# A change to a kernel

A Trainium2 kernel in raw Bass. Each change is traced through the code before it is run; then its result is given, and at the end why.

## The inputs

From the reference program:

~~~python
D_MODEL = 1024
BATCH = 1
SEQ = 512
DEPTH = 2
GRID_W = 64
CTX_LEN = 256
Q_BLOCK = 128
EPS = 1e-6
ROPE_BASE = 10000.0
H_A = 8
Q_LORA = 384
KV_LORA = 256
NOPE_A = 64
ROPE_A = 32
V_A = 64
H_B = 4
DH_B = 64
V_B = 2 * DH_B
D_FF = 2816
CONV_W = 3
QKV_B = H_B * 2 * DH_B
IN_W = Q_LORA + KV_LORA + ROPE_A + 3 * QKV_B + 2 * D_MODEL
N_EVEN = (DEPTH + 1) // 2
N_ODD = DEPTH // 2
POOL_WINDOWS = (2, 4, 8, 16)
POOL_GROUPS = 4
POOL_WIDTH = D_MODEL // 2
POOL_GDIM = POOL_WIDTH // POOL_GROUPS
SGU_GROUPS = 4
SGU_WIDTH = D_MODEL // 2
SGU_GDIM = SGU_WIDTH // SGU_GROUPS
SGU_CHUNK = 128
EVEN_IN = POOL_WIDTH + 2 * SGU_WIDTH
EVEN_MIX = POOL_WIDTH + SGU_WIDTH
NSA_HEADS = 8
NSA_KV_GROUPS = 2
NSA_HPG = NSA_HEADS // NSA_KV_GROUPS
NSA_HEAD_DIM = 64
NSA_WIDTH = NSA_HEADS * NSA_HEAD_DIM
NSA_KV_WIDTH = NSA_KV_GROUPS * NSA_HEAD_DIM
CMP_BLOCK = 32
CMP_STRIDE = 16
CMP_HIDDEN = 128
SEL_BLOCK = 64
SEL_TOPK = 16
WINDOW = 512
FORCE_SCORE = 1.0e4
ROPE_THETA = 500000.0
def setup_inputs(seed=0):
    out = dict(first_inputs(seed))
    for name, value in second_inputs(seed + 1).items():
        if name != "x":
            out[name + "_2"] = value
    return out
def setup_inputs(seed=0):
    import zlib
    import numpy as np
    out = dict(_drawn_inputs(seed))
    spreads = {}
    factors = {'g_mix': 8.0,
     'g_ffn': 3.745,
     'g_q': 8.0,
     'g_kv': 8.0,
     'lam_q1': 7.201,
     'lam_k1': 8.0,
     'lam_q2': 6.692,
     'lam_k2': 7.873,
     'g_sub': 8.0,
     'conv_b': 8.0,
     'ev_sgu_ln_b_2': 6.504,
     'od_cmp_k_pos_2': 8.0}
    for name, (base, spread) in spreads.items():
        noise = np.random.default_rng([zlib.crc32(name.encode()), seed]).standard_normal(out[name].shape)
        drawn = base * np.exp(spread * noise) if base else spread * noise
        out[name] = __import__('jax').numpy.asarray(drawn.astype(out[name].dtype))
    for name, factor in factors.items():
        out[name] = (out[name] * factor).astype(out[name].dtype)
    return out
~~~

## The kernel

This version passes the check below. Parts that the changes do not touch are left out, as marked.

~~~python
import itertools
import math
from contextlib import ExitStack
import numpy as np
from concourse import mybir
P = 128
D = 1024
DC = D // P
N_LAT, N_CTX = 512, 256
N_TOK = N_LAT + N_CTX
CTX, LAT = (0, N_CTX), (N_CTX, N_TOK)
DEPTH = 2
GRID_W = 64
EPS = 1e-6
H_A, NOPE_A, ROPE_A, V_A = 8, 64, 32, 64
# ... lines 16 to 97 left out
    for _ in range(LAYERS[name]):
# ... lines 99 to 133 left out
    def wait_ge(self, signal, *key):
        if signal.known is None:
            return
        self.wait_count(signal.sem, signal.name, signal.known[key] * signal.step)
# ... lines 138 to 143 left out
        self.name, self.views, self.signals = name, views, signals
# ... lines 145 to 159 left out
    def back(self, key, signal, *event):
        self.given[key] = signal.name, event
        return signal(*event)
# ... lines 163 to 172 left out
        self.arena, self.at, self.end = arena, start, end
# ... lines 174 to 213 left out
HEADS = [("A", h) for h in range(H_A)] + [("B", h) for h in range(H_B)]
def pairs_of(streams):
    out = []
    for n, (kind, h) in enumerate(HEADS):
        for s in streams:
            for q0 in range(s[0], s[1], 2 * P):
                keys = N_TOK if s == LAT else N_CTX
                out.append(dict(n=n, kind=kind, h=h, s=s, q0=q0, keys=keys, chunks=keys // (2 * P), i=len(out)))
    return out
# ... lines 223 to 229 left out
def head_items(layer, engine):
    streams = [LAT] if layer == DEPTH - 1 else [LAT, CTX]
    pairs = pairs_of(streams)
# ... lines 233 to 235 left out
    def pieces(n):
        kind, h = HEADS[n]
# ... lines 238 to 253 left out
        steps[-2].append(("prepare",))
        return steps
    plan = [dict(scores=[], pieces=[]) for _ in slots]
    start, at = [], 0
    for p in pairs:
        for a in range(2):
            t = 2 * p["i"] + a
            if p["i"] == 0:
                start.append(("scores", t))
                continue
            at = max(at, first[p["i"]] - 3 + a)
            plan[at]["scores"].append(("scores", t))
    scored = {t: x for x, slot in enumerate(plan) for _, t in slot["scores"]}
    for n in range(1, len(HEADS)):
        steps = pieces(n)
        lo = scored.get(2 * per_head * (n - 1) - 1, -1) + 1 if n > 1 else 0
        hi = scored[2 * per_head * n] - 1
        for i, step in enumerate(steps):
            plan[lo + i * (hi - lo) // len(steps)]["pieces"].append(step)
    gates = [[] for _ in slots]
    second_kind = first[H_A * per_head]
    for x, of_chunk in zip(GATE_AT[len(streams)], EARLY):
        for y, key in zip(x, [(m, s, g) for m, s, g in early_gates(streams) if m == of_chunk]):
            gates[second_kind + y].append(("gate",) + key)
        gates[second_kind + x[-1]].append(("prepare",))
    out = []
    for i, step in enumerate(pieces(0)):
        if i == len(streams):
            out += [("v_a", t) for t in range(N_TOK // P)]
# ... lines 283 to 289 stand in the diff
        out.append(("values", i, c))
        if c == p["chunks"] - 1 and p["kind"] == "B":
            ob.setdefault("ob_square", []).append((x, i))
# ... lines 293 to 297 left out
    for x, (i, c) in enumerate(slots):
        scores = plan[x]["scores"]
        if engine != "act":
            out += scores[0:1]
        out.append(("turn", i, c))
        out += late
        late = []
        of_norm(x, "ob_sum")
        values.append((i, c))
        if len(values) > 2:
            of_values(x, *values.pop(0))
# ... lines 309 to 315 stand in the diff
        for step in plan[x]["pieces"]:
            out += step
            late += [("late",) + y for y in step if y[0] in ("a_q", "a_k")]
        out += scores[1:]
        of_norm(x, "ob_norm")
        of_norm(x, "ob_square")
    out += late
    for x, y in enumerate(values, len(slots)):
        of_values(x, *y)
        of_norm(x, "ob_square")
    for what in ("ob_sum", "ob_root", "ob_norm"):
        of_norm(len(slots) + len(values), what)
    return out
def build(nc, dram, out, book):
    with ExitStack() as ctx:
        n_stat = 6
# ... lines 332 to 347 left out
        arena = ctx.enter_context(nc.sbuf_tensor("arena", [P, arena_n], F32))
# ... lines 349 to 358 left out
        pe, act, dve, pool, sp = (Queue() for _ in range(5))
        banks = buffers("bank", [psum[:, b * BANK:(b + 1) * BANK] for b in range(8)])
# ... lines 361 to 365 left out
        product = signal("product")
        turned = signal("turned")
        copied = signal("copied")
# ... lines 369 to 374 left out
        exped = signal("exped")
# ... lines 376 to 380 left out
        halves_sum = signal("halves_sum")
        w_lo = signal("w_lo")
        scaled = signal("scaled")
# ... lines 384 to 387 left out
        stat = signal("stat")
        weighed = signal("weighed")
# ... lines 390 to 399 left out
        pooled = signal("pool_added")
# ... lines 401 to 418 left out
        ident, ones = common(P), common(P)
        stats = common(n_stat, 6)
# ... lines 421 to 440 left out
        lam_s = lay(DEPTH, 5)
# ... lines 442 to 515 left out
        def mm3(dst, pairs, gates=()):
# ... lines 517 to 539 left out
        def act_square(site, s, c, view, **more):
            row = rows.take(act, site, s, c)[:, 0:view.shape[-1]]
            act.e.activation(row, view, ACT.Square, **more).then_inc(*squared(site, s, c))
# ... lines 543 to 554 left out
        def pool_square_summed(site, s, c, n, w, which):
            if 0 < c < n - 1:
                acc = rstd[:, which, 0:w]
                pool.wait_ge(squared, site, s, c)
                if c > 1:
                    pool.wait_ge(pooled, site, s, c - 1)
                pool.e.tensor_tensor(acc, acc, rows.at(site, s, c)[:, 0:w], ALU.add).then_inc(
                    *rows.back((site, s, c), pooled, site, s, c))
        def pe_square_summed(site, s, n, w, which):
            pe.wait_ge(pooled, site, s, n - 2)
# ... lines 565 to 586 left out
        def mine(l):
            return STREAMS[:1] if l == DEPTH - 1 else STREAMS
        def sp_setup():
            sp.e.dma_start(silu_c, dram["c_pair"].rearrange("(c p) t -> p c t", p=P)).then_inc(*c_in())
            sp.e.dma_start(ident, dram["ident"]).then_inc(*ident_in())
# ... lines 592 to 604 left out
            sp.e.dma_start(lam_q, dram["lam"][:, 0].rearrange("l p a n -> p l a n")).then_inc(*lam_in("q"))
            sp.e.dma_start(lam_k, dram["lam"][:, 1].rearrange("l p a n -> p l a n")).then_inc(*lam_in("k"))
# ... lines 607 to 627 left out
        def act_setup():
# ... lines 629 to 643 left out
            act.wait_ge(dotted, "lam")
            act.e.activation(lam_s[:, :, 2:4], lam_s[:, :, 0:2], ACT.Exp).then_inc(*exped("lam"))
            act_prepare()
        def dve_setup():
# ... lines 648 to 667 left out
            dve.e.tensor_reduce(lam_s[:, :, 0:2], lam_p, AX.X, ALU.add).then_inc(*dotted("lam"))
            dve.wait_ge(exped, "lam")
            for l in range(DEPTH):
                dve.e.scalar_tensor_tensor(
                    out=lam_s[:, l, 4:5], in0=lam_s[:, l, 3:4], scalar=-lam_inits[l], in1=lam_s[:, l, 2:3],
                    op0=ALU.add, op1=ALU.subtract).then_inc(*modded("lam", l))
# ... lines 674 to 677 left out
            dve.wait_ge(copied, "ada", ADA_ON_PE[-1])
# ... lines 679 to 682 left out
        def dve_mods(l, groups, streams):
            for g in groups:
                for s in range(streams):
                    v = mods[l][:, g * DC:(g + 1) * DC, s]
                    a = C1["b_ada"][0] + g * DC
                    dve.e.tensor_tensor(v, v, vec[:, l, a:a + DC], ALU.add).then_inc(*modded("bias", l, g, s))
        def dve_gain(l, which, g, gname, streams):
            a = C1[gname][0]
            for s in range(streams):
                dve.wait_ge(modded, "bias", l, g, s)
                dve.e.scalar_tensor_tensor(
                    out=gain[:, which, :, s], in0=mods[l][:, g * DC:(g + 1) * DC, s], scalar=1.0,
                    in1=vec[:, l, a:a + DC], op0=ALU.add, op1=ALU.mult).then_inc(*modded("gain", l, which, s))
        mod_y = {which: buffers(f"mod_{which}", v) for which, v in
                 ((0, mod_rows), (1, [arena[:, ffn_rows_at + i * T2:ffn_rows_at + (i + 1) * T2] for i in range(2)]))}
        def dve_modulate(l, which, shift_group, site):
            for i, s in enumerate(STREAMS if which == 0 else mine(l)):
# ... lines 700 to 702 left out
                for c in range(DC + 1):
                    if c < DC:
                        y = mod_y[which].take(dve, l, s, c)[:, 0:n]
                        dve.e.scalar_tensor_tensor(
                            out=y, in0=X[:, c, s[0]:s[1]], scalar=gain[:, which, c, i:i + 1], in1=rstd[:, i, 0:n],
                            op0=ALU.mult, op1=ALU.mult).then_inc(*scaled(l, which, s, c))
                    if c:
# ... lines 710 to 712 left out
                        dve.e.scalar_tensor_tensor(
                            out=lo, in0=y, scalar=mod(l, shift_group, c - 1, i), in1=hi.bitcast(F32), op0=ALU.add,
                            op1=ALU.subtract).then_inc(*mod_y[which].back((l, s, c - 1), h_lo, l, which, s, c - 1))
        def act_modulate(l, which, shift_group):
            for i, s in enumerate(STREAMS if which == 0 else mine(l)):
                for c in range(DC):
                    hi, _ = h_part(c, *s)
                    act.wait_ge(scaled, l, which, s, c)
# ... lines 721 to 732 left out
        spare = Layout(arena, wide_at, wide_at + 2 * D)
        PT.append(spare(2, 4 * P, words=split_words))
        ROWS6 = [PR[:, j, :] for j in range(3)] + [row_all[:, 0:N_TOK], rstd_all[:, 0:N_TOK], spare(N_TOK)]
        rot_r = head_lay(P, words=split_words)
        CQF, CKVF = wide_rows(Q_LORA // P, N_TOK), wide_rows(KV_LORA // P, N_TOK)
        KT = wide_rows(N_LAT)
        assert wide_rows.at <= head_lay.at - P
# ... lines 740 to 745 stand in the diff
        VA = Layout(arena, common_end, common_end + DC * N_TOK)(6, H_A, P, words=split_words)
        x_lay = Layout(arena, common_end, common_end + DC * N_TOK)
        OS_B, SQ_B = x_lay(2, N_TOK), x_lay(2, N_TOK)
# ... lines 749 to 753 left out
        def pe_latents(l):
            for name, dst, _, parts, _ in LATENTS:
                n = dst.shape[1]
                squares = []
                for blk, m0, mn in parts:
# ... lines 759 to 766 left out
                    for m in range(mn):
                        for i, s in enumerate(latent_streams(l, name)):
# ... lines 769 to 772 left out
                            if len(squares) >= len(latent_streams(l, name)):
                                pe_square(*squares.pop(0))
# ... lines 775 to 783 left out
        def act_latents(l):
            for name, dst, split, parts, _ in LATENTS:
                n = dst.shape[1]
                for blk, m0, mn in parts:
                    act_prepare()
                    for m in range(m0, m0 + mn):
                        for s in latent_streams(l, name):
# ... lines 791 to 794 left out
                            act.wait_ge(copied, name, l, m, s)
# ... lines 796 to 809 left out
            act.e.activation(KRF[kr, CTX[0]:CTX[1]], banks.at("kr", l, CTX)[kr, 0:N_CTX], ACT.Copy,
                             scale=kc("scale_a")[kr, :]).then_inc(*banks.back(("kr", l, CTX), copied, "kr", l, CTX))
            act.wait_ge(roped, l, "kr")
            act.wait_ge(copied, "kr", l, CTX)
# ... lines 814 to 820 left out
        def dve_latents(l):
# ... lines 822 to 846 left out
            dve.e.tensor_tensor(KRF[kr, lat], KRF[kr, lat], KT[kr, :], ALU.add).then_inc(*roped(l, "kr"))
            for b in range(2):
                for at in (kr, kr2):
                    dve.wait_ge(w_half, "kr", l, b, kr.start)
                    dve.e.scalar_tensor_tensor(out=KH[at, b, 1, :], in0=KRF[kr, :], scalar=1.0 / a_scale,
                                               in1=KH[kr, b, 0, :].bitcast(F32), op0=ALU.mult, op1=ALU.subtract).then_inc(
# ... lines 853 to 859 stand in the diff
            return slice((h % 2) * V_A, (h % 2) * V_A + V_A)
        def tile_of(pairs, t):
# ... lines 862 to 870 left out
        def head_ready(l, n):
            kind, h = HEADS[n]
# ... lines 873 to 876 left out
            if kind == "A":
# ... lines 878 to 893 left out
        def pe_heads(l):
# ... lines 895 to 904 left out
            for item in head_items(l, "pe"):
# ... lines 906 to 952 left out
                elif what == "scores":
# ... lines 954 to 958 left out
                    subs = [slice(0, P)] if p["kind"] == "A" else [slice(0, 64), slice(64, P)]
# ... lines 960 to 970 left out
                    for sub in range(len(subs)):
                        ins[sub].then_inc(*product("scores", l, t, sub))
                elif what == "turn":
# ... lines 974 to 980 stand in the diff
                            kt = 2 * c + x
                            ins = pe.e.transpose(ps[:, j * P:(j + 1) * P], score_rows(2 * i + a)[:, kt * P:(kt + 1) * P],
                                                 ident)
                    ins.then_inc(*turned(l, i, c))
                elif what == "values":
                    i, c = at
                    p = pairs[i]
                    n, h = p["n"], p["h"]
# ... lines 989 to 1001 stand in the diff
                        pe.wait_ge(taken, "v_a", l, 5)
                    else:
                        pe.wait_ge(taken, "v_b", l, h // 2, 5)
                    for x in range(2):
                        hi, lo = (pt[:, s, 256 * x:256 * x + 256] for s in range(2))
                        first, stop, kt = c == 0 and x == 0, last and x == 1, 2 * c + x
                        if p["kind"] == "A":
                            if not first:
                                pe.e.matmul(o[0:V_A, :], VA[:, kt, h, 0:V_A], lo, start=False, stop=False)
                            ins = pe.e.matmul(o, VA[:, kt, h, :], hi, start=first, stop=stop)
                            if first:
                                ins = pe.e.matmul(o[0:V_A, :], VA[:, kt, h, 0:V_A], lo, start=False, stop=False)
# ... lines 1014 to 1017 left out
                    ins.then_inc(*product("values", l, i, c))
# ... lines 1019 to 1032 left out
        def pair_cols(p):
            return slice(p["q0"], p["q0"] + 2 * P)
        def score_bank(p, t, sub):
            return 2 * (t % 2) if p["kind"] == "A" else 2 * sub
        def act_heads(l):
# ... lines 1038 to 1040 left out
            for item in head_items(l, "act"):
# ... lines 1042 to 1044 left out
                elif what == "a_q":
                    n, h, s = at
                    hi = q_half(n, 0)[:, s[0]:s[1]]
                    if s == LAT:
                        act.wait_ge(scaled, "q", l, n)
# ... lines 1050 to 1084 left out
                elif what == "scores":
                    t, = at
                    p, _ = tile_of(pairs, t)
                    st = stats[:, t % n_stat, :]
# ... lines 1089 to 1091 left out
                    for sub in range(1 if p["kind"] == "A" else 2):
                        b = score_bank(p, t, sub) * BANK
                        if sub and t > 1 and pairs[t // 2 - 1]["kind"] == "B":
                            act.wait_ge(weighed, l, t - 2)
                        act.wait_ge(maxed, l, t, sub)
                        row = P2[:, t % 2, :] if sub else score_rows(t)
                        act.e.activation(row[:, 0:p["keys"]], psum[:, b:b + p["keys"]], ACT.Exp, bias=st[:, sub:sub + 1],
                                         accum_out=st[:, 2 + sub:3 + sub]).then_inc(
                            *banks.back(("s0", l, t, sub), exped, l, t, sub))
                        banks.also(("s1", l, t, sub), exped, l, t, sub)
                elif what == "turn":
                    i, c = at
                    n = chunk_no[i, c]
                    if n > 2:
                        act.wait_ge(product, "values", l, *chunks[n - 3])
                    act.wait_ge(turned, l, i, c)
                    act.e.activation(PT[n % 3][:, 0, :], banks.at("turn", l, i, c), ACT.Copy).then_inc(
                        *w_half("turn", l, i, c))
                elif what == "values":
                    i, c = at
                    p = pairs[i]
                    if c == p["chunks"] - 1:
                        act.wait_ge(product, "values", l, i, c)
# ... lines 1115 to 1125 stand in the diff
                    if j > 3:
                        act.wait_ge(gate_out[j % 4], l, j - 4)
                    else:
                        act.wait_ge(product, "values", l, *[c for c in chunks if pairs[c[0]]["kind"] == "A"][-1])
                    act.wait_ge(product, "gate", l, m, s, g)
                    act.e.activation(GS[:, j % 4, 0:s[1] - s[0]], banks.at("gate", l, m, s, g)[:, 0:s[1] - s[0]], ACT.Copy
                                     ).then_inc(*banks.back(("gate", l, m, s, g), copied, "gate", l, m, s, g))
# ... lines 1133 to 1139 stand in the diff
                    n, = at
                    for s in mine(l):
                        act.wait_ge(product, "ob", l, n, s)
                        act.e.activation(SQ_B[:, n % 2, s[0]:s[1]], banks.at("ob", l, n, s)[:, 0:s[1] - s[0]], ACT.Ln,
                                         bias=eps_col, scale=1.0 / P).then_inc(*banks.back(("ob", l, n, s), logged, "ob", l, n, s))
# ... lines 1145 to 1150 stand in the diff
            qt_last = [None]
            def qt_free():
                if qt_last[0]:
                    dve.wait_ge(taken, *qt_last[0])
            def weigh(t):
# ... lines 1156 to 1166 stand in the diff
            dve.wait_ge(normed, "ckv", l, 1, CTX)
            for item in head_items(l, "dve"):
                what, at = item[0], item[1:]
                if what == "prepare":
                    dve_prepare()
                elif what == "a_q":
                    n, h, s = at
                    if s == LAT:
# ... lines 1175 to 1178 left out
                        dve.e.tensor_tensor(QT, banks.at("q", l, n, s), kc("turn_a"), ALU.mult).then_inc(
                            *banks.back(("q", l, n, s), scaled, "q", l, n))
                        qt_last[0] = "q", l, n, s
                elif what == "late" and at[0] == "a_q":
# ... lines 1183 to 1191 left out
                elif what == "late":
# ... lines 1193 to 1197 left out
                elif what == "v_a":
                    t, = at
                    dve.wait_ge(w_half, "v_a", l, t)
                    dve.e.tensor_tensor(VA[:, t, :, V_A:P], banks.at("v_a", l, t).rearrange("p (h n) -> p h n", h=H_A),
                                        VA[:, t, :, 0:V_A].bitcast(F32), ALU.subtract).then_inc(
# ... lines 1203 to 1226 left out
                elif what == "b_rope":
# ... lines 1228 to 1233 left out
                    dve.e.tensor_tensor(QT, QT, ps, ALU.add).then_inc(
# ... lines 1235 to 1238 left out
                    qt_last[0] = "qk"[g], l, n, LAT
                elif what == "scores":
                    t, = at
# ... lines 1242 to 1248 stand in the diff
                        dve.e.tensor_reduce(st[:, sub:sub + 1], psum[:, b:b + p["keys"]], AX.X, ALU.max, negate=True
                                            ).then_inc(*maxed(l, t, sub))
                elif what == "weigh":
# ... lines 1252 to 1263 stand in the diff
                        *banks.back(("turn", l, i, c), taken, "turn", l, i, c))
                elif what == "values":
                    i, c = at
# ... lines 1267 to 1283 stand in the diff
                    n, = at
                    dst = OS_B[:, n % 2, tokens_of(l)]
                    dve.wait_ge(rooted, "ob", l, n)
# ... lines 1287 to 1297 left out
        def dve_ada(slots, part, count):
            for _ in range(count):
# ... lines 1300 to 1306 left out
                for s in range(streams):
# ... lines 1308 to 1310 left out
                    dve.e.tensor_tensor_reduce(part.get("junk", rstd_all), ADA[slots[n % len(slots)]], wide[:, s, :], 1.0, 0.0, ALU.mult,
                                               ALU.add, mods[al][:, 2 * b + j, s:s + 1]).then_inc(*dotted(*dots[-1]))
# ... lines 1313 to 1323 left out
        def merge_steps(l):
            return [(m, s) for m in range(DC) for s in mine(l)]
# ... lines 1326 to 1332 stand in the diff
                if m not in EARLY:
                    w = pe_block("w_in", l, 6 + H_B + m)
# ... lines 1335 to 1431 left out
        def pool_merge(l):
            for j in range(4):
                pool.wait_ge(gate_out[j], l, len(early_gates(mine(l))) - 4 + j)
            for i, (m, s) in enumerate(merge_steps(l)):
                n = s[1] - s[0]
                pool.wait_ge(scaled, "branch", l, m, s, 1)
# ... lines 1438 to 1470 left out
        def dve_out(l):
# ... lines 1472 to 1478 left out
            for m, s in merge_steps(l):
# ... lines 1480 to 1485 left out
                dve.e.scalar_tensor_tensor(out=x, in0=banks.at("out", l, m, s)[:, 0:s[1] - s[0]], scalar=mod(l, 2, m, i),
                                           in1=x, op0=ALU.mult, op1=ALU.add).then_inc(
# ... lines 1488 to 1536 left out
        def act_ffn(l):
            steps = up_steps(l)
            for i, (half, m, s) in enumerate(steps):
# ... lines 1540 to 1542 left out
                for g in range(2):
# ... lines 1544 to 1550 left out
                    act.e.activation(y, banks.at("up", l, half, m, s, g)[:, 0:n], ACT.Identity, bias=vc(l, "conv_b", ch),
                                     scale=vc(l, "conv_w", 2 * FC + ch)).then_inc(*copied("up", l, half, m, s, g))
# ... lines 1553 to 1782 left out
        def act_evict(key, dst, func=ACT.Copy, cols=slice(0, T2), **more):
# ... lines 1784 to 2205 left out
        def act_keys():
            for br, g, half in KEY_SPLITS:
                src = (KX, KY)[br][half_at(g), :]
                act.wait_ge(pooled, "rope2", ("ks", "kw")[br])
# ... lines 2210 to 2216 left out
        def act_queries(c):
            for h in (2 * c, 2 * c + 1):
                act.wait_ge(pooled, "rope2", f"q{c}")
# ... lines 2220 to 2227 left out
        def dve_blocks(kv):
            src = (KC, VC)[kv]
            dve.wait_ge(*((pooled, "rope2", "kc") if kv == 0 else (copied, "od", "vc")))
# ... lines 2231 to 2236 left out
        def pe_compress():
# ... lines 2238 to 2246 left out
            pe.wait_ge(activated, "cmp", 0, 1)
            pe.e.matmul(ps[:, 0:64], W2[:, 0, :], row_all[:, 512:576], start=True, stop=True).then_inc(*product("cmp_k"))
            ps = banks.take(pe, "cmp_v", place=turn6.next())
            pe.wait_ge(activated, "cmp", 1, 1)
# ... lines 2251 to 2254 left out
        def act_compress():
            act_tables(GELU)
            for kv in range(2):
                ps = banks.at("cmp", kv)
                act.wait_ge(product, "cmp", kv)
                act.e.activation(cmp_bias[:, kv:kv + 1], ps[:, 2 * N_CMP:2 * N_CMP + 1], ACT.Copy).then_inc(
                    *copied("cmp_bias", kv))
                act.wait_ge(copied, "cmp_bias", kv)
# ... lines 2263 to 2297 left out
        def pe_cmp_turn():
            for b in range(2):
                ps = banks.take(pe, "cmp_turn", b, place=4 + b)
                pe.wait_ge(weighed, "cmp", b)
                for x in range(4):
                    ins = pe.e.transpose(ps[:, x * P:(x + 1) * P], PC[b][:, x * P:(x + 1) * P], ident)
                ins.then_inc(*turned("cmp", b))
        def cmp_units(view):
            return view.rearrange("p (u n) -> p u n", u=16)[:, :, 0:N_CMP]
        def dve_cmp_max():
            mask = K2["cmp_mask"][0]
            mask = con2[:, mask:mask + TT * 32].rearrange("p (t n) -> p t n", t=TT)[:, :, 0:N_CMP]
            for b in range(2):
# ... lines 2311 to 2317 left out
                ins.then_inc(*banks.back(("cmp_s", b), scaled, "cmp_mask", b))
                dve.wait_ge(scaled, "cmp_mask", b)
                dve.e.tensor_reduce(cmp_max[:, b, :], p, AX.X, ALU.max).then_inc(*maxed("cmp", b))
                dve.wait_ge(maxed, "cmp", b)
                dve.e.tensor_tensor(p, p, cmp_max[:, b, :].unsqueeze(2).broadcast_to([P, 16, N_CMP]), ALU.subtract
                                    ).then_inc(*scaled("cmp_max", b))
        def dve_cmp_weigh():
            for b in range(2):
                p = cmp_units(PC[b])
                dve.wait_ge(exped, "cmp", b)
                dve.e.tensor_reduce(cmp_sum[:, b, :], p, AX.X, ALU.add).then_inc(*stat("cmp_sum", b))
                dve.wait_ge(stat, "cmp_sum", b)
                dve.e.reciprocal(cmp_sum[:, b, :], cmp_sum[:, b, :]).then_inc(*stat("cmp_inverse", b))
                dve.wait_ge(stat, "cmp_inverse", b)
                dve.wait_ge(scaled, "nsa_gates")
                s = cmp_sum[:, b, :].rearrange("p (h t) -> p h t", h=4)
                dve.e.tensor_tensor(s, s, GT[:, :, 12 * b:12 * b + 12:3].rearrange("p t h -> p h t"), ALU.mult).then_inc(
                    *stat("cmp_gate", b))
                dve.wait_ge(stat, "cmp_gate", b)
                dve.e.tensor_tensor(p, p, cmp_sum[:, b, :].unsqueeze(2).broadcast_to([P, 16, N_CMP]), ALU.mult).then_inc(
                    *weighed("cmp", b))
        def act_cmp():
            for b in range(2):
                act.wait_ge(scaled, "cmp_max", b)
                act.e.activation(cmp_units(PC[b]), cmp_units(PC[b]), ACT.Exp).then_inc(*exped("cmp", b))
        def act_cmp_turn():
            for b in range(2):
                act.wait_ge(turned, "cmp", b)
# ... lines 2346 to 2359 left out
        def nsa_order(engine):
            first = {u: n for n, (u, c) in enumerate(chunk_list) if c == 0}
            at, after = {}, len(chunk_list)
            for i in reversed(range(len(NSA_UNITS))):
# ... lines 2364 to 2387 stand in the diff
        def pe_nsa():
            for what, *at in nsa_order("pe"):
                if what == "cmp_scores":
# ... lines 2391 to 2397 left out
                elif what == "fill":
# ... lines 2399 to 2411 left out
                elif what == "scores":
# ... lines 2413 to 2421 left out
                elif what == "turn":
                    u, c = at
                    ps = banks.take(pe, "nsa_turn", u, c, place=4 + chunk_no[u, c] % 2)
                    for a in range(2):
                        pe.wait_ge(weighed, "nsa", 2 * u + a)
# ... lines 2427 to 2453 left out
        def act_nsa():
            act_tables(ROOTS)
            for what, *at in nsa_order("act"):
# ... lines 2457 to 2467 left out
                elif what == "scores":
                    i, = at
                    st = stats[:, i % n_stat, :]
# ... lines 2471 to 2474 left out
                    for br in range(2):
                        act.e.activation(nsa_row(i, br), banks.at("nsa_s", i, br)[:, 0:nsa_row(i, br).shape[-1]], ACT.Exp,
                                         bias=st[:, br:br + 1], accum_out=st[:, 2 + br:3 + br]).then_inc(
                            *banks.back(("nsa_s", i, br), exped, "nsa", i, br))
                elif what == "weigh":
                    i, = at
                    st = stats[:, i % n_stat, :]
                    act.wait_ge(stat, "nsa_gate", i)
                    act.wait_ge(exped, "nsa", i, 1)
                    act.e.activation(nsa_row(i, 1), nsa_row(i, 1), ACT.Copy, scale=st[:, 5:6]).then_inc(*halved("nsa", i))
# ... lines 2485 to 2492 left out
                elif what == "values" and at[1] == len(nsa_chunks(at[0])) - 1:
                    u = at[0]
                    if u > 1:
                        act.wait_ge(scaled, "nsa_o", u - 2, 1)
                    act.wait_ge(product, "nsa_o", u)
                    act.e.activation(OU[0:64, 256 * (u % 2):256 * (u % 2) + 256], banks.views[6][64:P, 0:256],
                                     ACT.Copy).then_inc(*copied("nsa_o", u))
        def dve_nsa():
            for what, *at in nsa_order("dve"):
# ... lines 2502 to 2509 left out
                elif what == "scores":
# ... lines 2511 to 2513 left out
                    st = stats[:, i % n_stat, :]
                    if i >= n_stat:
                        dve.wait_ge(halved, "nsa", i - n_stat)
                    dve.wait_ge(product, "nsa_s", i, 1)
                    s = psum[:, 2 * (i % 2) * BANK:(2 * (i % 2) + 2) * BANK].rearrange("p (b n) -> p b n", b=2)
                    dve.e.tensor_reduce(st[:, 0:2], s[:, :, 0:n], AX.X, ALU.max, negate=True).then_inc(*maxed("nsa", i))
                elif what == "weigh":
                    i, = at
                    h, qt = NSA_UNITS[i]
                    st = stats[:, i % n_stat, :]
                    dve.wait_ge(exped, "nsa", i, 1)
                    dve.e.reciprocal(st[:, 4:6], st[:, 2:4]).then_inc(*stat("nsa_inverse", i))
                    dve.wait_ge(stat, "nsa_inverse", i)
                    dve.wait_ge(scaled, "nsa_gates")
                    dve.e.tensor_tensor(st[:, 4:6], st[:, 4:6], GT[:, qt, 3 * h + 1:3 * h + 3], ALU.mult).then_inc(
                        *stat("nsa_gate", i))
                    dve.wait_ge(stat, "nsa_gate", i)
                    dve.e.tensor_scalar(nsa_row(i, 0), nsa_row(i, 0), st[:, 4:5], None, ALU.mult).then_inc(
# ... lines 2532 to 2538 left out
                elif what == "values" and at[1] == len(nsa_chunks(at[0])) - 1:
                    u = at[0]
                    hp, qt = NSA_PAIRS[u]
                    dve.wait_ge(copied, "nsa_o", u)
                    for a in range(2):
                        dve.e.tensor_tensor(OY[half_at(a), hp, qt * P:(qt + 1) * P],
                                            banks.views[6][0:64, a * P:(a + 1) * P],
                                            OU[0:64, 256 * (u % 2) + a * P:256 * (u % 2) + (a + 1) * P], ALU.add).then_inc(
# ... lines 2547 to 2558 left out
        def act_odd(site):
# ... lines 2560 to 2563 left out
            act.e.activation(ident_r, ident, ACT.Copy).then_inc(*halved("ident"))
# ... lines 2565 to 2571 left out
        def dve_odd(site):
# ... lines 2573 to 2575 left out
            dve.wait_ge(copied, "od", "gt", TT - 1)
# ... lines 2577 to 2588 left out
            dve.wait_ge(scaled, "nsa_o", len(NSA_PAIRS) - 1, 1)
# ... lines 2590 to 2593 left out
        def pool_odd(site):
# ... lines 2595 to 2600 left out
            pool.wait_ge(pooled, "rope2", "q3")
# ... lines 2602 to 2613 left out
        def pe_retention():
            outs = []
            for what, h in RET_ORDER:
                x = h % 2
                if what == "s":
                    pe.wait_ge(pooled, "rope2", f"rq{h}")
                    pe.wait_ge(pooled, "rope2", f"rk{h}")
# ... lines 2621 to 2629 left out
                elif what == "o":
                    ps = banks.take(pe, "ret_o", h, place=turn6.next())
                    pe.wait_ge(copied, "od", "rv1", TT - 1)
                    pe.wait_ge(weighed, "ret", h, TT - 1)
# ... lines 2634 to 2638 left out
                elif what == "mean":
                    ps = banks.take(pe, "ret_mean", h, place=turn6.next())
                    pe.wait_ge(copied, "ret_o", h)
# ... lines 2642 to 2662 left out
        def act_retention():
            act_tables(SILU)
            for what, h in RET_ORDER:
# ... lines 2666 to 2673 left out
                elif what == "o":
                    act.wait_ge(*((scaled, "ret", h - 2) if h > 1 else (pooled, "rope2", RET_ROPE[-1][0])))
# ... lines 2676 to 2690 left out
                elif what == "split":
                    k = h
                    act.wait_ge(product, "ret_g", RET_H - 1)
                    act.wait_ge(*((scaled, "nsa_o", 4 * k + 3, 1) if k < 4 else (normed, "ret", k - 4)))
                    act.e.activation(h2_part(k, *ALL)[0], OY[:, k, :], ACT.Copy).then_inc(*h_hi("od_y", ALL, k))
        def dve_retention():
            dve.wait_ge(dec_in)
            for what, h in RET_ORDER:
                x = h % 2
                r = rstd[:, x, :]
                if what == "s":
                    for j in range(TT):
# ... lines 2703 to 2706 left out
                        dve.e.tensor_tensor(ST[:, x, j, 0:n], banks.at("ret_s", h, j)[:, 0:n], DEC[:, h, 0:n], ALU.mult
                                            ).then_inc(*banks.back(("ret_s", h, j), weighed, "ret", h, j))
                elif what == "g" and x == 0:
                    dve_prepare()
                elif what == "mean":
                    dve.wait_ge(product, "ret_mean", h)
                    dve.e.scalar_tensor_tensor(out=RO[x], in0=banks.at("ret_mean", h), scalar=-1.0 / P, in1=RO[x],
                                               op0=ALU.mult, op1=ALU.add).then_inc(
                        *banks.back(("ret_mean", h), conv, "ret", h))
                elif what == "root":
                    dve.wait_ge(rooted, "ret", h)
                    dve.e.scalar_tensor_tensor(out=r, in0=RO[x], scalar=vx("gn_g", h), in1=r, op0=ALU.mult, op1=ALU.mult
                                               ).then_inc(*scaled("ret", h))
                    dve.wait_ge(scaled, "ret", h)
                    dve.wait_ge(copied, "ret_g", h)
# ... lines 2722 to 2733 left out
        def sp_errand(what, *rest):
# ... lines 2735 to 2742 left out
                _, nk, w = block_shape(*key)
                sp.e.dma_start(raw[slot][:, 0:nk * w], flat(*key)).then_inc(*raw_in[slot](*key))
            elif what == "store_o":
# ... lines 2746 to 2752 stand in the diff
                l, n = rest
                sp.wait_ge(normed, "ob", l, n)
                sp.e.dma_start(o_store[4 + HEADS[n][1], :, tokens_of(l)], OS_B[:, n % 2, tokens_of(l)]).then_inc(
                    *ob_out[n % 2](l, n))
            elif what == "store_gate":
                l, m, s, g = rest
                j = gate_no(l, m, s, g)
                sp.wait_ge(copied, "gate", l, m, s, g)
                sp.e.dma_start(g_store[EARLY.index(m), :, g, s[0]:s[1]], GS[:, j % 4, 0:s[1] - s[0]]).then_inc(
                    *gate_out[j % 4](l, j))
            elif what == "load_gate":
# ... lines 2764 to 2770 left out
                else:
                    sp.wait_ge(product, "values", l, *chunk_numbers(pairs_of(mine(l)))[0][-1])
# ... lines 2773 to 2778 left out
            elif what == "load_wide":
                l, = rest
                chunks, _ = chunk_numbers(pairs_of(mine(l)))
                sp.wait_ge(product, "values", l, *chunks[-1])
# ... lines 2783 to 2899 left out
                act_gained(f"ffn_{l}", l, ("ev_y", "od_y")[l])
                act_glu(l)
# ... lines 2902 to 2907 stand in the diff
            for l in range(DEPTH):
                (pool_even, pool_odd)[l](f"mix_{l}")
# ... lines 2910 to 2946 left out
def const_arrays():
# ... lines 2948 to 2963 left out
        a, _ = cols[name]
# ... lines 2965 to 2999 left out
    def inv(theta, dim):
# ... lines 3001 to 3075 left out
    for _ in range(2):
# ... lines 3077 to 3084 left out
~~~

## The check

Each version is built for the chip and then run in the instruction-level simulator with its race detector on. The run must end, and the outputs must be finite and agree with the reference within bounds. A version can fail by a data race, a semaphore race, a deadlock, NaN or inf, wrong values, a read of memory that it has not written, or a refusal by the build. The simulator fills memory that was never written with NaN and refuses most reads of bytes that still belong to an earlier tile.

## Change 1, to the kernel above

~~~diff
--- before.py
+++ after.py
@@ -283,7 +283,7 @@
         out += step
         out += [("late",) + x for x in step if x[0] in ("a_q", "a_k")]
     out += start
-    second = {2 * p["i"] + a for p in pairs for a in range(2) if p["kind"] == "B"}
+    out += [("weigh", t) for _, t in start]
     late, weigh, values, ob = [], [], [], {}
     def of_values(x, i, c):
         p = pairs[i]
@@ -309,7 +309,7 @@
         if engine == "act":
             out += scores[0:1]
         out += [("weigh", t) for t in weigh]
-        weigh = [t for _, t in scores if t in second]
+        weigh = [t for _, t in scores]
         of_norm(x, "ob_root")
         out += gates[x]
         late += [("gate_out",) + y[1:] for y in gates[x] if y[0] == "gate"]
@@ -740,6 +740,7 @@
         low_lay = Layout(arena, region, half_n0)
         OS_A = low_lay(2, 2 * P)
         QT = low_lay(T2)
+        OS_HI = spare(2 * P)
         KRF = arena[:, region:region + N_TOK]
         VB = Layout(arena, half_n0, arena_n)(6, H_B, 2 * P, words=split_words)
         P2 = Layout(arena, half_n0 + 6 * H_B * 2 * P, half_n0 + (CQ.shape[2] + 2) * 2 * N_TOK)(2, N_TOK)
@@ -853,7 +854,7 @@
                         *taken("kr", l, b, at.start))
         o_store = nc.dram_tensor("o_store", (8, P, N_TOK), F32).ap()
         O_BANK = 6
-        o, inv = banks.views[O_BANK][:, 0:2 * P], banks.views[O_BANK][:, 2 * P:4 * P]
+        o = banks.views[O_BANK][:, 0:2 * P]
         o_out = [load(f"o_stored_{i}") for i in range(2)]
         ob_out = [load(f"ob_stored_{i}") for i in range(2)]
         def half_rows(h):
@@ -974,7 +975,7 @@
                     i, c = at
                     ps = banks.take(pe, "turn", l, i, c, place=gen.next())
                     for a in range(2):
-                        pe.wait_ge(*((exped, l, 2 * i + a, 0) if pairs[i]["kind"] == "A" else (weighed, l, 2 * i + a)))
+                        pe.wait_ge(weighed, l, 2 * i + a)
                     for x in range(2):
                         for a in range(2):
                             j = 2 * x + a
@@ -989,13 +990,6 @@
                     last = c == p["chunks"] - 1
                     if c == 0:
                         banks.take(pe, "o", l, i, place=O_BANK)
-                        m = V_A if p["kind"] == "A" else P
-                        for a in range(2):
-                            t = 2 * i + a
-                            pe.wait_ge(stat, "inverse", l, t)
-                            ins = pe.e.matmul(inv[0:m, a * P:(a + 1) * P],
-                                              stats[:, t % n_stat, 4:5].broadcast_to([P, m]), ident, start=True, stop=True)
-                        ins.then_inc(*product("inverse", l, i))
                     pt = PT[chunk_no[i, c] % 3]
                     pe.wait_ge(taken, "turn", l, i, c)
                     if p["kind"] == "A":
@@ -1115,11 +1109,16 @@
                         if p["kind"] == "A":
                             if i > 1:
                                 act.wait_ge(o_out[i % 2], l, i - 2)
-                            act.e.activation(OS_A[0:V_A, i % 2, :], o[V_A:P, :], ACT.Copy).then_inc(*copied("o", l, i))
+                            act.e.activation(OS_A[0:V_A, i % 2, :], o[V_A:P, :], ACT.Copy).then_inc(*copied("o_lo", l, i))
+                            if i:
+                                act.wait_ge(pooled, "o", l, i - 1)
+                            act.e.activation(OS_HI[0:V_A, :], o[0:V_A, :], ACT.Copy).then_inc(
+                                *banks.back(("o", l, i), copied, "o", l, i))
                         else:
                             if p["h"] > 1:
                                 act.wait_ge(ob_out[p["n"] % 2], l, p["n"] - 2)
-                            act.e.activation(OS_B[:, p["n"] % 2, pair_cols(p)], o, ACT.Copy).then_inc(*copied("o", l, i))
+                            act.e.activation(OS_B[:, p["n"] % 2, pair_cols(p)], o, ACT.Copy).then_inc(
+                                *banks.back(("o", l, i), copied, "o", l, i))
                 elif what == "gate":
                     m, s, g = at
                     j = gate_no(l, m, s, g)
@@ -1133,7 +1132,7 @@
                 elif what == "ob_square":
                     i, = at
                     n = pairs[i]["n"]
-                    act.wait_ge(scaled, "o", l, i)
+                    act.wait_ge(copied, "o", l, i)
                     act.e.activation(SQ_B[:, n % 2, pair_cols(pairs[i])], OS_B[:, n % 2, pair_cols(pairs[i])], ACT.Square
                                      ).then_inc(*squared("ob", l, i))
                 elif what == "ob_root":
@@ -1145,6 +1144,14 @@
                     r = SQ_B[:, n % 2, tokens_of(l)]
                     act.wait_ge(logged, "ob", l, n, mine(l)[-1])
                     act.e.activation(r, r, ACT.Exp, scale=-0.5).then_inc(*rooted("ob", l, n))
+        def pool_heads(l):
+            pairs = pairs_of(mine(l))
+            for p in pairs:
+                if p["kind"] == "A":
+                    i = p["i"]
+                    dst = OS_A[0:V_A, i % 2, :]
+                    pool.wait_ge(copied, "o", l, i)
+                    pool.e.tensor_tensor(dst, dst, OS_HI[0:V_A, :], ALU.add).then_inc(*pooled("o", l, i))
         def dve_heads(l):
             pairs = pairs_of(mine(l))
             _, dve_chunks = chunk_numbers(pairs)
@@ -1156,11 +1163,17 @@
                 p, _ = tile_of(pairs, t)
                 st = stats[:, t % n_stat, :]
                 row, row2 = score_rows(t)[:, 0:p["keys"]], P2[:, t % 2, 0:p["keys"]]
+                if p["kind"] == "A":
+                    dve.wait_ge(exped, l, t, 0)
+                    dve.e.reciprocal(st[:, 4:5], st[:, 2:3]).then_inc(*stat("inverse", l, t))
+                    dve.wait_ge(stat, "inverse", l, t)
+                    dve.e.tensor_scalar(row, row, st[:, 4:5], None, ALU.mult).then_inc(*weighed(l, t))
+                    return
                 dve.wait_ge(exped, l, t, 1)
                 dve.e.reciprocal(st[:, 4:6], st[:, 2:4]).then_inc(*stat("inverse", l, t))
                 dve.wait_ge(stat, "inverse", l, t)
-                dve.e.scalar_tensor_tensor(out=st[:, 5:6], in0=st[:, 5:6], scalar=lam_s[:, l, 4:5], in1=st[:, 2:3],
-                                           op0=ALU.mult, op1=ALU.mult).then_inc(*stat("lam", l, t))
+                dve.e.tensor_scalar(row, row, st[:, 4:5], None, ALU.mult).then_inc(*stat("row", l, t))
+                dve.e.tensor_scalar(st[:, 5:6], st[:, 5:6], lam_s[:, l, 4:5], None, ALU.mult).then_inc(*stat("lam", l, t))
                 dve.wait_ge(stat, "lam", l, t)
                 dve.e.scalar_tensor_tensor(out=row, in0=row2, scalar=st[:, 5:6], in1=row, op0=ALU.mult, op1=ALU.add
                                            ).then_inc(*weighed(l, t))
@@ -1242,7 +1255,7 @@
                     p, _ = tile_of(pairs, t)
                     st = stats[:, t % n_stat, :]
                     if t >= n_stat:
-                        dve.wait_ge(product, "inverse", l, (t - n_stat) // 2)
+                        dve.wait_ge(weighed, l, t - n_stat)
                     for sub in range(1 if p["kind"] == "A" else 2):
                         b = score_bank(p, t, sub) * BANK
                         dve.wait_ge(product, "scores", l, t, sub)
@@ -1252,12 +1265,6 @@
                     weigh(*at)
                 elif what == "turn":
                     i, c = at
-                    if c == 0:
-                        if pairs[i]["kind"] == "A":
-                            for t in (2 * i, 2 * i + 1):
-                                st = stats[:, t % n_stat, :]
-                                dve.wait_ge(exped, l, t, 0)
-                                dve.e.reciprocal(st[:, 4:5], st[:, 2:3]).then_inc(*stat("inverse", l, t))
                     hi, lo = (PT[dve_chunks[i, c] % 3][:, j, :] for j in range(2))
                     dve.wait_ge(w_half, "turn", l, i, c)
                     dve.e.tensor_tensor(lo, banks.at("turn", l, i, c), hi.bitcast(F32), ALU.subtract).then_inc(
@@ -1267,17 +1274,8 @@
                     p = pairs[i]
                     if c < p["chunks"] - 1:
                         continue
-                    dve.wait_ge(copied, "o", l, i)
                     if p["kind"] == "A":
-                        dst = OS_A[0:V_A, i % 2, :]
-                        dve.e.tensor_tensor(dst, o[0:V_A, :], dst, ALU.add).then_inc(*halves_sum("o", l, i))
-                        dve.wait_ge(halves_sum, "o", l, i)
-                        dve.e.tensor_tensor(dst, dst, inv[0:V_A, :], ALU.mult).then_inc(
-                            *banks.back(("o", l, i), scaled, "o", l, i))
                         errand("store_o", l, i)
-                    else:
-                        dst = OS_B[:, p["n"] % 2, pair_cols(p)]
-                        dve.e.tensor_tensor(dst, dst, inv, ALU.mult).then_inc(*banks.back(("o", l, i), scaled, "o", l, i))
                 elif what == "gate_out":
                     errand("store_gate", l, *at)
                 elif what == "ob_norm":
@@ -1326,7 +1324,7 @@
         def pe_merge(l):
             pairs = pairs_of(mine(l))
             for i in (len(pairs) - 2, len(pairs) - 1):
-                pe.wait_ge(scaled, "o", l, i)
+                pe.wait_ge(copied, "o", l, i)
             for s in mine(l):
                 pe.wait_ge(logged, "ob", l, len(HEADS) - 1, s)
             for m in range(DC):
@@ -2364,24 +2362,25 @@
                 after = at[i] = min(first[i // 2] - 3 + i % 2, after - 1)
             assert all(at[i] >= first[i // 2 - 2] - 1 for i in at if i > 5)
             pieces = [("fill", c, j) for c in range(len(RET_IN)) for j in range(4)]
-            out, late = [("cmp_scores",), ("prepare",)], []
+            out, late, evict = [("cmp_scores",), ("prepare",)], [], []
             for x in range(min(at.values()), len(chunk_list) + 2):
                 slot = dict(scores=[("scores", i) for i in at if at[i] == x],
                             turn=[("turn",) + chunk_list[x]] if 0 <= x < len(chunk_list) else [],
                             weigh=[("weigh", i) for i in at if at[i] == x - 1],
                             values=[("values",) + chunk_list[x - 2]] if x > 1 else [],
                             cmp=[("cmp_weigh",)] * (x == -3) + [("cmp_turn",)] * (x == -1),
-                            late=late, fill=[pieces.pop(0)] if pieces else [])
-                late = []
+                            late=late, evict=evict, fill=[pieces.pop(0)] if pieces else [])
+                late, evict = [], []
                 for _, c, j in slot["fill"]:
                     if j == 3:
-                        late += [("fill_out", c)] + [("prepare",)] * (c % 2)
+                        evict += [("fill_out", c)]
+                        late += [("prepare",)] * (c % 2)
                 order = dict(pe="scores turn cmp values fill", dve="scores weigh turn cmp values late",
-                             act="turn values scores weigh cmp late")[engine]
+                             act="evict turn values scores weigh cmp late")[engine]
                 for part in order.split():
                     out += slot[part]
             assert not pieces
-            return out + late
+            return out + evict + late
         def nsa_row(i, br):
             at = (NPR[:, i % 6, br] if i % 6 < 4 else NPR_MORE[:, i % 6 - 4, br])
             return at[:, 0:(NSA_UNITS[i][1] + 1) * P]
@@ -2746,7 +2745,7 @@
                 l, i = rest
                 p = pairs_of(mine(l))[i]
                 q = slice(p["q0"], p["q0"] + 2 * P)
-                sp.wait_ge(scaled, "o", l, i)
+                sp.wait_ge(pooled, "o", l, i)
                 sp.e.dma_start(o_store[p["h"] // 2, half_rows(p["h"]), q], OS_A[0:V_A, i % 2, :]).then_inc(
                     *o_out[i % 2](l, i))
             elif what == "store_ob":
@@ -2902,6 +2901,7 @@
         def pool_program():
             pool_setup()
             for l in range(DEPTH):
+                pool_heads(l)
                 pool_merge(l)
                 pool_out(l)
                 pool_ffn(l)
~~~

### Trace

1. The hunks in order.
 - `head_items`: `("weigh", t)` for tiles 0 and 1 after `start`; `weigh` now lists A tiles as well as B.
 - New `OS_HI = spare(2 * P)`; `inv` (bank 6, columns 256-511) goes.
 - `pe_heads`: turns wait `weighed` for both kinds; the inverse matmuls go.
 - `act_heads`: A output leaves as two copies, `copied("o_lo")` and `copied("o")`; bank 6 comes back on `copied`; `ob_square` waits `copied`.
 - New `pool_heads`: adds `OS_HI` into `OS_A`, signals `pooled("o")`.
 - `dve_heads`: A and B rows are scaled by the reciprocal; the stats guard is `weighed`; the output add and multiplies go.
 - `pe_merge` and `store_o` change their waits.
 - `nsa_order`: `fill_out` moves from `late` to `evict`, first in an ACT slot.
 - `pool_program` calls `pool_heads(l)` first in each layer.

2. Is each tile weighed before its turn? Layer 0 pairs have 3, 3, 1 chunks per head, so `first` is 0, 3, 6, 7, 10. Tiles 0 and 1 are scored and weighed in `start`. Pair 1: tile 2 at slot 0, tile 3 at slot 1; weighed in slots 1 and 2, turned in slot 3. Pair 2: tiles 4, 5 at slots 3, 4; weighed in 4, 5, turned in 6. Pair 3: `max(4, 4)` puts tile 6 in slot 4, tile 7 in 5; weighed in 5, 6, turned in 7. In general the weigh slot is at most `first - 1`. Layer 1 has pairs of 3 chunks only, and the same bound holds. The last tiles are scored before the last slots, so none is dropped.

3. Can DVE stall in a weigh? Slot 1: DVE emits scores(3), turn(1), weigh(2). Weigh(2) needs `exped` of tile 2, emitted by ACT at slot 0 after its turn, needing `maxed` of tile 2, emitted by DVE first thing in slot 0. Each dependency lies earlier in the other queue; no cycle.

4. Are the six stats slots safe? Tile 6 reuses slot 0: `dve.wait_ge(weighed, l, t - n_stat)` waits tile 0, whose weigh is in `start`. Tile 7 waits tile 1. Tile 8, slot 7, waits tile 2, weighed in slot 1. The weigh was the last reader of columns 2-5, and ACT writes columns 2 and 3 only after `maxed` of the new tile. PE no longer reads stats, so its missing wait protects nothing.

5. Arithmetic of B. Formerly column 5 became lam * s1 / s2, then the output was divided by s1. Now `row` is multiplied by 1/s1, column 5 becomes lam / s2, and `row = row2 * st5 + row`. That is the same value. Is the first multiply complete before `row` is read? It increments `stat` before `lam` does on the same semaphore, and `dve.wait_ge(stat, "lam", l, t)` needs a count including both. The reciprocal has its own wait before either read. The Trainium skill (VectorE) warns that DRAIN alone does not make such reads safe; here every dependent read has a semaphore.

6. Arithmetic of A. Each row is scaled by its query's 1/sum, queries being on partitions before the transpose. Keys stop at `p["keys"]`: 256 for CTX, one chunk, so no unscaled column is turned. The operation is in place at identical addresses, all SBUF, one tensor input. PE waits `weighed`, which follows `exped`. The next `exped` into the row is six tiles on; its guard, around line 1089, is left out, but the reader it must wait for is still the PE transpose.

7. Bank 6. Does the first matmul still start the group? `start=first` with `VA[:, kt, h, :]` covers 128 partitions and 256 columns; the `lo` matmul on 64 partitions follows with `start=False`. The inverse matmul was not needed to clear bits. Partitions 64-127 hold hi times V_lo, partitions 0-63 the rest, so the sum of the two copies is the output.

8. Can PE reuse bank 6 during an ACT read? `back` is tied to the second copy, `copied("o")`. The first copy increments the same semaphore earlier on ACT, whose queue the Trainium skill on PSUM calls strict FIFO, so the awaited count contains both. DVE no longer touches the bank. `pe_merge` waits the same event for the last two pairs.

9. `OS_HI` space and lifetime. `spare` spans 2*D = 2048 words: PT takes 2*512 = 1024, the row 768, `OS_HI` 256; total exactly 2048. It fits, on the printed allocations. Its first write follows `product("values", l, 0, last)`. ACT waits `pooled("o", i - 1)` before overwriting. Who overwrites the region afterwards? `load_wide` runs on SP, which has by then waited `pooled` in every `store_o`; the last A add is therefore before it.

10. `OS_A`. Trip i=0: ACT writes slot 0, then OS_HI; Pool waits `copied("o", l, 0)`, whose count covers `o_lo`; it adds; SP waits `pooled` and stores. Trip i=1: slot 1, ACT waits `pooled` 0. Trip i=2: ACT waits `o_out[0]` of pair 0. The last A pair is 23 in layer 0 and 15 in layer 1; both follow the same path. Operands start at partition 0 and are SBUF, so GpSimd is legal; its PSUM ban is met because the halves are copied out first.

11. Pool queue: does the added block deadlock? It precedes `pool_merge`, which waits for gates stored in the B phase; the A additions need only ACT. ACT waits on Pool for the previous pair only.

12. `OS_B`. ACT writes after `ob_out` of n - 2; the square waits `copied`. DVE's `ob_norm` waits `rooted`, reached through `logged`, the PE product and the squares, hence after all copies. Removing the DVE multiply leaves no unguarded reader.

13. The DVE wait on `copied("o")` is gone. Did it order other writes? The PT lo half waits `w_half`, which ACT gives after `product("values")` three chunks back. Score operands are covered by DVE's own `product("scores")` waits. Remaining QT and K guards are partly left out.

14. NSA: ACT at slot x+1 now begins by waiting for fill c, issued at the end of PE slot x. Does PE slot x need something from ACT slot x+1? Its scores need `exped` two tiles back, its turn needs weighs from slot x-1 or earlier, and its values concern chunk x-2. None does. `prepare` stays in `late`. DVE's order omits `evict`, so it would skip `fill_out`; whether DVE had a branch for it is left out, and the eviction by name belongs to ACT. The destination guards of that eviction are left out too.

15. Nothing printed leads to a failure. The riskiest new access is ACT's overwrite of `OS_HI` while Pool adds; `act.wait_ge(pooled, "o", l, i - 1)` closes it. Remaining doubt lies in the left-out `fill_out` branch and unseen waiters on the removed `scaled("o")` events. The forecast is a pass.

Verdict before the run: it passes the check (chance of passing: 82 in 100).

### Result

The version passed the check. It also gave the right result on a Trainium2 chip.

## Why change 1 passed

A near version failed with a data race:

~~~text
RaceCondition: Single-core race (core 0)
WRITE(arena) without proper synchronization with prior op READ(arena) which is Pool instruction #8, but this WRITE is only synchronized with Pool instructions through #6.
Prior Instruction I-28942 :  PL TensorTensor wait:S[copied]>=16 out=[dt.float32@arena_set+17159:[[36800, 64], [1, 256]]] in=[dt.float32@arena_set+17159:[[36800, 64], [1, 256]], dt.float32@arena_set+6206:[[36800, 64], [1, 256]]] op=AluOpType.add  update:S[pool_added]++1
Current Instruction I-24948 : ACT Activation out=[dt.float32@arena_set+6206:[[36800, 64], [1, 256]]] in=[dt.float32@psum_set+3072:[[4096, 64], [1, 256]], 0, 1, 0] func=ActivationFunctionType.Copy  update:S[copied]++1
~~~

From that version to this one:

~~~diff
--- before.py
+++ after.py
@@ -1111,4 +1111,6 @@
                                 act.wait_ge(o_out[i % 2], l, i - 2)
                             act.e.activation(OS_A[0:V_A, i % 2, :], o[V_A:P, :], ACT.Copy).then_inc(*copied("o_lo", l, i))
+                            if i:
+                                act.wait_ge(pooled, "o", l, i - 1)
                             act.e.activation(OS_HI[0:V_A, :], o[0:V_A, :], ACT.Copy).then_inc(
                                 *banks.back(("o", l, i), copied, "o", l, i))
~~~

The weak point is `OS_HI`. `OS_A` has two slots, `OS_A[0:V_A, i % 2, :]`, but `OS_HI = spare(2 * P)` is one buffer that ACT rewrites for each A pair while Pool reads it in `pool.e.tensor_tensor(dst, dst, OS_HI[0:V_A, :], ALU.add)`. The wait `act.wait_ge(o_out[i % 2], l, i - 2)` starts at i = 2 and reaches only the add of pair i - 2, through the SP store. `act.wait_ge(pooled, "o", l, i - 1)` covers the add of pair i - 1.

The near version differs by that wait alone. Its message names the Pool TensorTensor reading arena 6206 as second input and the ACT Copy writing arena 6206 from PSUM: the `OS_HI` read and the next `OS_HI` copy. The ACT write was synchronized only through Pool #6, the read being #8. The pair is likely the add of pair 0 against the copy of pair 1, since 17159 is likely the first `OS_A` slot; the message gives no pair index.

The deciding rule, from the message: a write must be ordered after the prior read on another engine. Reverse ordering, `pool.wait_ge(copied, "o", l, i)`, protects only the read's data.

The trace in hindsight. The forecast was right. Step 10 decided it, with step 15 naming the `OS_HI` overwrite and the wait that closes it. 

Recounted: `first` 0, 3, 6, 7, 10; spare 1024 + 768 + 256 = 2048 words; last A pairs 23 and 15.

Steps 6, 13 and 14 rest partly on left-out guards, and step 9's claim that `load_wide` follows every `store_o` rests on unprinted errand order. The trace did not test the first pair of layer 1, where `if i:` gives no wait. The pass settles in the simulator the doubts about `fill_out` and removed `scaled("o")` events; the chip's right result is a separate observation of output only.

To carry over. When an elementwise step moves to another engine through a new single buffer beside a two-slot one, check that the writer waits for the reader's previous trip; a wait inherited from the two-slot buffer reaches only two trips back.
